# A change to a kernel

A Trainium2 kernel in Tile for eight cores. Each change is traced through the code before it is run; then its result is given, and at the end why.

## The inputs

From the reference program:

~~~python
D_MODEL = 1024
BATCH = 1
SEQ = 512
DEPTH = 2
CHUNK = 64
N_META = 16
Q_BLOCK = 128
EPS = 1e-6
N_BRANCH = 4
CONV_W = D_MODEL // 4
CONV_K = 3
MLSTM_HEADS = 4
MLSTM_HEAD_DIM = D_MODEL // 16
MLSTM_W = MLSTM_HEADS * MLSTM_HEAD_DIM
S5_GROUP_CH = 16
S5_W = D_MODEL // 4
S5_GROUPS = S5_W // S5_GROUP_CH
S5_STATE = 64
S5_DT_MIN = 1e-3
S5_DT_MAX = 1e-1
S5_C_SCALE = 0.5
MLA_HEADS = 8
MLA_NOPE = 64
MLA_ROPE = 32
MLA_V = 64
MLA_Q_LORA = 3 * D_MODEL // 8
MLA_KV_LORA = D_MODEL // 4
ROPE_THETA = 10000.0
MLA_W = MLA_HEADS * MLA_V
BRANCH_WIDTHS = (CONV_W, MLSTM_W, S5_W, MLA_W)
MIX_W = CONV_W + MLSTM_W + S5_W + MLA_W
D_FF = 4 * D_MODEL
IN_SPLITS = (
    N_BRANCH * D_MODEL,
    CONV_W, CONV_W, CONV_W,
    MLSTM_W, MLSTM_W, MLSTM_W, MLSTM_W,
    MLSTM_HEADS, MLSTM_HEADS,
    S5_W,
    MLA_Q_LORA, MLA_KV_LORA, MLA_ROPE,
)
IN_W = sum(IN_SPLITS)
kernel_name = "chunk_causal_gated_hybrid_encoder"
~~~

The reference program's inputs, by name, type and shape, before any split over the cores:

~~~text
x: bfloat16 [1, 512, 1024]
meta: bfloat16 [16, 1024]
norm_gains: bfloat16 [2, 4, 1024]
w_in: bfloat16 [2, 1024, 6824]
conv_w: bfloat16 [2, 3, 256]
mlstm_gate_b: bfloat16 [2, 8]
mlstm_norm: bfloat16 [2, 256]
s5_a_re: bfloat16 [2, 16, 64]
s5_a_im: bfloat16 [2, 16, 64]
s5_log_step: bfloat16 [2, 16]
s5_b_re: bfloat16 [2, 16, 64, 16]
s5_b_im: bfloat16 [2, 16, 64, 16]
s5_c_re: bfloat16 [2, 16, 16, 64]
s5_c_im: bfloat16 [2, 16, 16, 64]
s5_d: bfloat16 [2, 256]
s5_glu: bfloat16 [2, 256, 512]
mla_q_norm: bfloat16 [2, 384]
mla_kv_norm: bfloat16 [2, 256]
mla_w_uq: bfloat16 [2, 384, 768]
mla_w_ukv: bfloat16 [2, 256, 1024]
w_branch: bfloat16 [2, 1280, 1024]
w_out: bfloat16 [2, 1024, 1024]
mlp_w1: bfloat16 [2, 1024, 4096]
mlp_w2: bfloat16 [2, 4096, 1024]
~~~

## The kernel

This version passes the check below. Parts that the changes do not touch are left out, as marked.

~~~python
import numpy as np
import concourse.bass as bass
from concourse import mybir
F32, F16, BF = mybir.dt.float32, mybir.dt.float16, mybir.dt.bfloat16
AF = mybir.ActivationFunctionType
ALU = mybir.AluOpType
AX = mybir.AxisListType
D, T, NM, EPS = 1024, 528, 16, 1e-6
X0 = 496
SC = 96.0 ** -0.5
S5S = 64.0
TWO_PI = 6.2831845
MAGIC = 12582912.0
GROUPS = [list(range(8))]
LNEXP, SINTANH, EXPTANH = "natural_log_exp_and_others", "silu_and_others", "exp_and_others"
OFF_CB, OFF_Q, OFF_K, OFF_V, OFF_O, OFF_IF, OFF_SU, OFF_CQ, OFF_KR = 4096, 4864, 5120, 5376, 5632, 5888, 5896, 6152, 6792
def input_shard_spec():
    c = ("core_a", "core_b", "hbm")
    return {
        "x": (None, c, None), "meta": (c, None), "conv_w": (None, None, c), "mlstm_norm": (None, c),
        "s5_a_re": (None, c, None), "s5_a_im": (None, c, None), "s5_log_step": (None, c),
        "s5_b_re": (None, c, None, None), "s5_b_im": (None, c, None, None),
        "s5_c_re": (None, c, None, None), "s5_c_im": (None, c, None, None), "s5_d": (None, c),
        "mla_w_uq": (None, None, c), "mla_w_ukv": (None, None, c), "w_branch": (None, None, c),
        "mlp_w1": (None, None, c), "mlp_w2": (None, c, None),
    }
# ... lines 27 to 41 left out
    return (qcs.astype(np.float32), np.stack(own).astype(np.float32), sel, np.eye(128, dtype=np.float16),
            np.broadcast_to(np.arange(T, dtype=np.float32), (128, T)).copy())
def kernel(tc, ins, outs):
    nc = tc.nc
    class Ordered:
        def __init__(self, eng):
            self.eng = eng
        def __getattr__(self, name):
            f = getattr(self.eng, name)
            def call(*a, **k):
                return tc.keep_in_program_order(f(*a, **k))
            return call
    V, S, TE, PO, SY = (Ordered(e) for e in (nc.vector, nc.scalar, nc.tensor, nc.gpsimd, nc.sync))
    P = nc.gpsimd
# ... lines 56 to 60 left out
    with ExitStack() as st:
# ... lines 62 to 66 left out
        def big(nm):
            return pp.tile([128, 1024], F32, name=nm, tag="big", bufs=2)
        spare = pp.tile([128, 512], F32, name="spare", tag="spare")
        def warm(n):
            for _ in range(n):
                TE.matmul(spare[:], lhsT=eye[:], rhs=cosT[0][:, 0:512], start=True, stop=True)
        def small(shape, dtype, nm):
            return pp.tile(shape, dtype, name=nm, tag="sm", bufs=3)
        def ctile(shape, dtype, nm):
            return cp.tile(shape, dtype, name=nm, tag=nm)
        def atile(shape, dtype, nm, bufs=1, tag=None):
            return ap_.tile(shape, dtype, name=nm, tag=tag or nm, bufs=bufs)
        def ttile(dtype, nm, bufs=2, shape=(128, T), tag=None):
            return tp_.tile(list(shape), dtype, name=nm, tag=tag or nm, bufs=bufs)
        def act_set(name):
            S.preload_act_table_set(name)
        ACT = S.activation
        def hold_tile(t):
            tc.keep_in_program_order(P.memset(t, 0.0))
        act_set(LNEXP)
# ... lines 87 to 89 left out
        eye = ctile([128, 128], F16, "eye")
# ... lines 91 to 95 left out
        W = [dict(), dict()]
        win = ins["w_in"]
        def rows(ap, kk):
            return ap.rearrange("(k p) c -> p k c", p=128)
        def cols(l, base, n):
            return rows(win[l, :, bass.ds(base, n)], 8)
        def load_L(l):
            w = W[l]
            w["L"] = wp.tile([128, 8, 680], BF, name=f"wl{l}", tag="wl")
            for k in range(0, 8, 4):
                SY.dma_start(out=w["L"][:, k:k + 4, 0:672], in_=rows(win[l, :, OFF_CQ:OFF_CQ + 672], 8)[:, k:k + 4])
            SY.dma_start(out=w["L"][:, :, 672:680], in_=rows(win[l, :, OFF_IF:OFF_IF + 8], 8))
            w["gb"] = wp.tile([66, 8], BF, name=f"gb{l}", tag=f"gb{l}")
            SY.dma_start(out=w["gb"][:], in_=ins["mlstm_gate_b"][l].partition_broadcast(66))
        def load_A(l, hold):
            w = W[l]
            w["A"] = wp.tile([128, 8, 128], BF, name=f"wa{l}", tag=f"wa{l}")
            if hold:
                hold_tile(w["A"][0:1, 0, 0:1])
            for i, o in enumerate((OFF_SU, OFF_CB, OFF_CB + 256, OFF_CB + 512)):
                SY.dma_start(out=w["A"][:, :, 32 * i:32 * i + 32], in_=cols(l, pid * 32 + o, 32))
        def load_C(l):
            w = W[l]
            w["C"] = wp.tile([128, 8, 128], BF, name=f"wc{l}", tag=f"wc{l}")
            other = (pid + 1 - (pid % 2) * 2) * 32
            for i, (b, o) in enumerate(((pid * 32, OFF_O), (other, OFF_O), (pid * 32, OFF_V), (other, OFF_V))):
                SY.dma_start(out=w["C"][:, :, 32 * i:32 * i + 32], in_=cols(l, b + o, 32))
        def load_U(l):
            w = W[l]
            w["UKV"] = wp.tile([128, 2, 128], BF, name=f"ukv{l}", tag=f"ukv{l}")
            SY.dma_start(out=w["UKV"][:], in_=rows(ins["mla_w_ukv"][l], 2))
            w["UQ"] = wp.tile([128, 3, 128], BF, name=f"uq{l}", tag=f"uq{l}")
            uq = ins["mla_w_uq"][l].rearrange("(k p) c -> p k c", p=128)
            SY.dma_start(out=w["UQ"][:, :, 0:96], in_=uq)
            SY.dma_start(out=w["UQ"][:, :, 96:112], in_=uq[:, :, 80:96])
            SY.dma_start(out=w["UQ"][:, :, 112:128], in_=uq[:, :, 64:80])
        def load_B(l):
            w = W[l]
            w["B"] = wp.tile([128, 8, 128], BF, name=f"wb{l}", tag=f"wb{l}")
            head = (pid // 2) * 64
            SY.dma_start(out=w["B"][:, :, 0:64], in_=cols(l, head + OFF_Q, 64))
            SY.dma_start(out=w["B"][:, :, 64:128], in_=cols(l, head + OFF_K, 64))
        def load_G(l, hold):
            w = W[l]
            w["G"] = wp.tile([128, 8, 4, 128], BF, name=f"wg{l}", tag="wg")
            if hold:
                hold_tile(w["G"][0:1, 0, 0, 0:1])
            for b in range(4):
                SY.dma_start(out=w["G"][:, :, b, :], in_=cols(l, pid * 128 + b * 1024, 128))
        def load_br(l, hold):
            w = W[l]
            w["GLU"] = wp.tile([128, 2, 512], BF, name=f"glu{l}", tag="glu")
            w["BR"] = wp.tile([128, 10, 128], BF, name=f"br{l}", tag="br")
            if hold:
                hold_tile(w["GLU"][0:1, 0, 0:1])
            wb = ins["w_branch"][l]
            gl_ = ins["s5_glu"][l].rearrange("(r j c) n -> r j c n", j=2, c=16)
# ... lines 153 to 162 left out
        def load_gr(l, i):
            w = W[l]
            w[f"g{i}"] = wp.tile([66, D], BF, name=f"gr{l}{i}", tag=f"gr{i}")
            SY.dma_start(out=w[f"g{i}"][:], in_=ins["norm_gains"][l, i].partition_broadcast(66))
        def load_O(l, hold):
            w = W[l]
            w["O"] = wp.tile([128, 8, D], BF, name=f"wo{l}", tag="wo")
            if hold:
                hold_tile(w["O"][0:1, 0, 0:1])
            for c in range(2):
                SY.dma_start(out=w["O"][:, :, 512 * c:512 * c + 512], in_=rows(ins["w_out"][l], 8)[:, :, 512 * c:512 * c + 512])
            load_gr(l, 1)
        def load_ff(l, hold):
            w = W[l]
            w["1"] = wp.tile([128, 8, 512], BF, name=f"w1{l}", tag="w1")
            if hold:
                hold_tile(w["1"][0:1, 0, 0:1])
            SY.dma_start(out=w["1"][:], in_=rows(ins["mlp_w1"][l], 8))
            w["2"] = wp.tile([128, 4, D], BF, name=f"w2{l}", tag="w2")
            SY.dma_start(out=w["2"][:], in_=rows(ins["mlp_w2"][l], 4))
            load_gr(l, 3)
# ... lines 184 to 186 left out
        are = ctile([128, 2], BF, "are")
# ... lines 188 to 191 left out
        for g in range(2):
            P.dma_start(out=lst[64 * g:64 * g + 64, :], in_=ins["s5_log_step"][:, g].partition_broadcast(64))
        tau = ttile(F32, "tau_s", 1)
        P.dma_start(out=tau[:], in_=tau_d[:, :])
        epsb = ctile([128, 1], F32, "epsb")
        V.memset(epsb[:], EPS)
        lneps = ctile([64, 1], F32, "lneps")
        V.memset(lneps[:], float(np.log(EPS / 64)))
        b80 = ctile([64, 1], F32, "b80")
        V.memset(b80[:], 80.0)
        ones1 = ctile([128, 1], F32, "ones1")
        V.memset(ones1[:], 1.0)
        neg1 = ctile([1, 1], F32, "neg1")
# ... lines 205 to 220 left out
        V.memset(vv[:], 1.0)
        mv = ctile([128, 5, 128], F16, "mv")
        V.memset(mv[:], 1.0)
        mx = ctile([128, 5], F32, "mx")
        V.memset(mx[:], 0.0)
        SL = atile([128, 6, 66], F16, "SL")
# ... lines 227 to 234 left out
        e32 = ctile([66, 66], F32, "e32")
        V.tensor_copy(e32[:], eye[0:66, 0:66])
        def collect(dst, src, stream=None, **kw):
            with tc.collective(replica_groups=GROUPS, shared_outs=[dst], sems=1, stream=stream) as cc:
                (recv,) = cc.sems
                inc = cc.remote_dma_broadcast_einops(dst, src, remote_sem=recv, **kw)
                cc.wait_inc(recv, inc, acquire=[dst])
        def mm(nm_, m, terms, meta=True, wide=False):
            ps = big(nm_) if meta or wide else small([128, 512], F32, nm_)
            n = len(terms)
            for i, (lt, rx, rm) in enumerate(terms):
                ox = ps[0:m, 512:1024] if meta else ps[0:m, 0:512]
                if len(rx.shape) == 3:
                    ox = ox.rearrange("p (r t) -> p r t", r=rx.shape[1])
                TE.matmul(ox, lhsT=lt, rhs=rx, start=i == 0, stop=i == n - 1)
                if meta:
                    om = ps[0:m, X0:512]
                    if len(rm.shape) == 3:
                        om = om.rearrange("p (r t) -> p r t", r=rm.shape[1])
                    TE.matmul(om, lhsT=lt, rhs=rm, start=i == 0, stop=i == n - 1)
            return ps[:, X0:1024] if meta else ps[:, :]
        def tt(o, a, b, op, e=V):
            e.tensor_tensor(o, a, b, op)
        def rstd(rs, s0, s1, eps):
            t_ = ttile(F32, "sse", 2, (66, 1))
            n = rs.shape[0]
            V.tensor_scalar(t_[0:n], s0, eps, None, ALU.add)
            ACT(rs, s1, AF.Ln, bias=t_[0:n])
            ACT(rs, rs, AF.Exp, scale=-0.5)
        gTs = []
        def make_gT():
            gps = small([128, 74], F16, "gps")
            g16 = ctile([74, 128], F16, "g16")
            V.tensor_copy(g16[:], gain[:])
            TE.transpose(gps[:, 0:74], g16[:], eye[0:74, 0:74])
            gT = ctile([128, 74], F32, "gT")
            V.tensor_copy(gT[:], gps[:])
            gTs.append(gT)
        def norm_T(n, gc, send, lo=None):
            ssq = ttile(F32, "ssq", 2, (66, 2))
            for c in range(2):
# ... lines 276 to 322 left out
        def col():
            _n[0] += 1
            return sx[:, _n[0] - 1, :]
# ... lines 326 to 329 left out
        phs = [[ttile(F32, f"ph{l}{i}", 1, tag=(("bb", "na"), ("nM", "rt"))[l][i]) for i in range(2)] for l in range(2)]
# ... lines 331 to 346 left out
        def s5_phase(l, e):
            a, b = phs[l]
            e.tensor_scalar(a[:], tau[:], ur[:, l:l + 1], None, ALU.mult)
            e.tensor_scalar(b[:], a[:], MAGIC, MAGIC, ALU.add, ALU.subtract)
            e.tensor_tensor(b[:], a[:], b[:], ALU.subtract)
            c_ = ttile(F32, "phc", 1, tag="yc")
            e.tensor_scalar(c_[:], b[:], 0.25, None, ALU.add)
            e.tensor_scalar(a[:], c_[:], MAGIC, MAGIC, ALU.add, ALU.subtract)
            e.tensor_tensor(a[:], c_[:], a[:], ALU.subtract)
        def s5_sin0():
            ACT(sth, ur, AF.Sin, scale=TWO_PI)
            ACT(cth, t2, AF.Sin, scale=TWO_PI)
        def s5_sin(l):
            ACT(sinT[l][:], phs[l][1][:], AF.Sin, scale=TWO_PI)
            ACT(cosT[l][:], phs[l][0][:], AF.Sin, scale=TWO_PI)
        BT = ctile([32, 2, 2, 128], F16, "BT")
        CT = ctile([128, 2, 3, 32], F16, "CT")
        DG = ctile([32, 2, 32], F16, "DG")
        DC = ctile([32, 2, 3, 32], F16, "DC")
# ... lines 366 to 370 left out
        def s5_loads():
            SY.dma_start(out=bre[:], in_=ins["s5_b_re"][:, :, :, :].rearrange("l g p h -> (g p) l h"))
            SY.dma_start(out=bim[:], in_=ins["s5_b_im"][:, :, :, :].rearrange("l g p h -> (g p) l h"))
            for g in range(2):
                for i, nm in enumerate(("s5_c_re", "s5_c_im")):
                    SY.dma_start(out=cbk[16 * g:16 * g + 16, :, i, 64 * g:64 * g + 64],
                                in_=ins[nm][:, g].rearrange("l h p -> h l p"))
            SY.dma_start(out=sd[:], in_=ins["s5_d"][:, :].rearrange("l c -> c l"))
            SY.dma_start(out=cw[:], in_=ins["conv_w"][:, :, :].rearrange("l k c -> c l k"))
            SY.dma_start(out=mng[:], in_=ins["mlstm_norm"][:, :].rearrange("l c -> c l"))
        def f32c(src, nm):
            return ctile(list(src.shape), F32, nm)
# ... lines 383 to 385 left out
        def s5_b():
            e = V
            V.reciprocal(den, den)
            V.tensor_scalar(den, den, S5S, None, ALU.mult)
            tt(lbr, mag, cth, ALU.mult, e)
            e.tensor_scalar(lbr, lbr, -1.0, None, ALU.add)
            tt(lbi, mag, sth, ALU.mult, e)
            tt(ta, lbr, arf, ALU.mult, e)
            tt(tb, lbi, aif, ALU.mult, e)
            tt(ta, ta, tb, ALU.add, e)
            tt(zr_, ta, den, ALU.mult, e)
            tt(tc_, lbi, arf, ALU.mult, e)
            tt(td, lbr, aif, ALU.mult, e)
            tt(tc_, tc_, td, ALU.subtract, e)
            tt(zi_, tc_, den, ALU.mult, e)
            tw2 = ctile([128, 2, 16], F32, "tw2")
            def bc(z):
                return z.unsqueeze(2).to_broadcast([128, 2, 16])
            for i, (za, zb, op) in enumerate(((zr_, zi_, ALU.subtract), (zi_, zr_, ALU.add))):
                tt(tw[:], bre[:], bc(za), ALU.mult, e)
                tt(tw2[:], bim[:], bc(zb), ALU.mult, e)
                for g in range(2):
                    ps = slice(64 * g, 64 * g + 64)
                    tt(bbk[ps, :, i, 16 * g:16 * g + 16], tw[ps], tw2[ps], op, e)
        def s5_c():
            V.tensor_copy(sdf[:], sd[:])
            V.tensor_copy(cwf[:], cw[:])
            for l in range(2):
                for i in range(3):
                    V.tensor_scalar(DC[:, l, i, :], eye[0:32, 0:32], cwf[:, l, i:i + 1], None, ALU.mult)
            V.tensor_copy(mngf[:], mng[:])
            V.tensor_scalar(cbh[:], cbk[:], 1.0 / S5S, None, ALU.mult)
            for l in range(2):
                V.tensor_scalar(DG[:, l, :], eye[0:32, 0:32], sdf[:, l:l + 1], None, ALU.mult)
        def s5_c1():
            for l in range(2):
                cps = small([128, 64], F16, "cps")
                for i in range(2):
                    TE.transpose(cps[:, 32 * i:32 * i + 32], cbh[:, l, i, :], eye[0:32, 0:32])
                V.tensor_copy(CT[:, l, 0, :], cps[:, 0:32])
                V.tensor_scalar(CT[:, l, 1, :], cps[:, 0:32], -1.0, None, ALU.mult)
                V.tensor_scalar(CT[:, l, 2, :], cps[:, 32:64], -1.0, None, ALU.mult)
        def s5_d():
            for l in range(2):
                bp = small([32, 256], F16, "bp")
                for i in range(2):
                    TE.transpose(bp[:, 128 * i:128 * i + 128], bbk[:, l, i, :], eye[:])
                V.tensor_copy(BT[:, l, :, :], bp[:].rearrange("p (a b) -> p a b", a=2))
        qcs = ctile([128, T], F32, "qcs_s")
        sel = ctile([40, 256], F16, "sel_s")
        for l in range(2):
# ... lines 437 to 445 left out
            qT, kT = ttile(F16, "qT", 1, (98, T)), ttile(F16, "kT", 1, (98, T))
# ... lines 447 to 467 left out
            def g1(wt):
                return [(wt[:, k, :], G1[:, :, k, 0:64], G1[:, :, k, 64:66]) for k in range(8)]
            def gl(lt, s0, n, rows_=128):
                return [(lt[:, s, :], GL[0:rows_, :, s0 + s, 0:64], GL[0:rows_, :, s0 + s, 64:66]) for s in range(n)]
            psA = mm("psA", 128, g1(w["A"])) if not first else None
            LD = F32 if first else F16
# ... lines 474 to 502 left out
            for i in (1, 0):
                V.tensor_scalar(dq[i][:], idl[:], lss[:, i:i + 1], None, ALU.mult)
            lps = small([128, 6, 66], F32, "lps")
            TE.matmul(lps[0:40, 5, :], lhsT=lat[:, 640:680], rhs=idl[:], start=True, stop=True)
            for k in (3, 4, 0, 1, 2):
# ... lines 508 to 512 left out
            GL = atile([128, 8, 6, 66], F16, "GL")
            collect(GL[:], SL[:], repeat="R p k f -> S p R k f")
            if first:
                psA = mm("psA", 128, g1(w["A"]))
            SA = ttile(F16, "SA", 1)
            ACT(SA[:], psA, AF.Copy)
            if first:
                load_br(0, True)
                load_O(0, False)
# ... lines 522 to 527 left out
            YS = atile([64, T], F16, "YS")
            YM = atile([32, T], F16, "YM")
            YB = atile([64, T], F16, "YB")
            co, si = cosT[l], sinT[l]
            bu = []
            def emit_bu():
                for i in range(2):
                    ps = mm("bu", 128, [(BT[:, l, i, :], SA[0:32, NM:T], SA[0:32, 0:NM])])
                    b_ = ttile(F16, f"bu{i}", 1)
                    ACT(b_[:], ps, AF.Copy)
                    bu.append(b_)
            p1, p2, p3, p4 = (ttile(F16, f"p{i}", 1) for i in range(4))
            rs_ = []
            mb = mag[:, l:l + 1].to_broadcast([128, T])
            def emit_z(i):
                z = ttile(F16, ("zi", "zr")[i], 1)
                V.tensor_tensor_scan(z[:], mb, (p3, p1)[i][:], 0.0, ALU.mult, ALU.add)
                rs_.append(z)
            def emit_p(e):
                tt(p3[:], bu[1][:], co[:], ALU.mult, e)
                tt(p4[:], bu[0][:], si[:], ALU.mult, e)
                tt(p3[:], p3[:], p4[:], ALU.subtract, e)
                if not first:
                    emit_z(0)
                tt(p1[:], bu[0][:], co[:], ALU.mult)
                tt(p2[:], bu[1][:], si[:], ALU.mult)
                tt(p1[:], p1[:], p2[:], ALU.add)
            def emit_r():
                zi, zr = rs_
                r1, r2, r3, r4 = (ttile(F16, f"p{i}", 1) for i in range(4))
                tt(r2[:], zi[:], si[:], ALU.mult, PO)
                tt(r4[:], zi[:], co[:], ALU.mult, PO)
                tt(r1[:], zr[:], co[:], ALU.mult)
                tt(r3[:], zr[:], si[:], ALU.mult)
                rs_.extend((r1, r2, r3, r4))
            GS = atile([128, 4, T], F16, "GS")
            def emit_psy():
                r1, r2, r3, r4 = rs_[2:]
                psyx = small([128, 512], F32, "psyx")
                psym = small([128, 16], F32, "psym")
                yt = [(CT[:, l, i, :], r_[:, NM:T], r_[:, 0:NM]) for i, r_ in ((0, r1), (2, r3), (1, r2), (2, r4))]
                yt.insert(0, (DG[:, l, :], SA[0:32, NM:T], SA[0:32, 0:NM]))
                for i, (lt, rx, rm) in enumerate(yt):
                    TE.matmul(psyx[0:32, :], lhsT=lt, rhs=rx, start=i == 0, stop=i == 4)
                    TE.matmul(psym[0:32, :], lhsT=lt, rhs=rm, start=i == 0, stop=i == 4)
                ACT(YS[32:64, NM:T], psyx[0:32, :], AF.Copy, scale=0.5)
                ACT(YS[32:64, 0:NM], psym[0:32, :], AF.Copy, scale=0.5)
                collect(GS[:], YS[:], repeat="R (j c) f -> S (R c) j f", sizes=dict(j=4, c=16))
            tg = {}
            class Fill:
                def __init__(self, b):
                    self.b, self.k = b, 0
                def step(self, n):
                    for _ in range(n):
                        k = self.k
                        TE.matmul(spare.rearrange("p (r t) -> p r t", r=8), lhsT=w["G"][:, k, self.b, :], rhs=G1[:, :, k, 0:64], start=k == 0, stop=k == 7)
                        self.k += 1
                def finish(self, fn=AF.Copy, sc_=1.0):
                    assert self.k == 8
                    g_ = ttile(F16, f"tg{self.b}", 1)
                    if mt:
                        psM = small([128, 16], F32, "psfm")
                        for k in range(8):
                            TE.matmul(psM.rearrange("p (r t) -> p r t", r=8), lhsT=w["G"][:, k, self.b, :], rhs=G1[:, :, k, 64:66], start=k == 0, stop=k == 7)
                    ACT(g_[:, NM:T], spare[:], fn, scale=sc_)
                    if mt:
                        ACT(g_[:, 0:NM], psM[:], fn, scale=sc_)
                    tg[self.b] = g_
            def gate(b, fn=AF.Copy, sc_=1.0):
                psx = small([128, 512], F32, "psgx")
                psM = small([128, 16], F32, "psgm") if mt else None
                for k in range(8):
                    lt = w["G"][:, k, b, :]
                    TE.matmul(psx.rearrange("p (r t) -> p r t", r=8), lhsT=lt, rhs=G1[:, :, k, 0:64], start=k == 0, stop=k == 7)
                    if mt:
                        TE.matmul(psM.rearrange("p (r t) -> p r t", r=8), lhsT=lt, rhs=G1[:, :, k, 64:66], start=k == 0, stop=k == 7)
                g_ = ttile(F16, f"tg{b}", 1)
                ACT(g_[:, NM:T], psx[:], fn, scale=sc_)
                if mt:
                    ACT(g_[:, 0:NM], psM[:], fn, scale=sc_)
                tg[b] = g_
            if first:
                s5_b()
                s5_c()
            up = ttile(F16, "up", 1, (32, T + 2))
            V.memset(up[:, 0:2], 0.0)
            tt(up[:, 2:T + 2], SA[64:96, :], SA[96:128, :], ALU.mult)
            if not first:
                emit_bu()
            if not first:
                emit_p(V)
            psC = mm("psC", 128, g1(w["C"]))
            sg = ttile(F32, "sg", 1, (64, T), tag="sg")
            vT = ttile(F16, "vT", 1, (64, T))
            ACT(sg[:], psC[0:64], AF.Relu, bias=b80[:])
            ACT(vT[:], psC[64:128], AF.Copy)
            psV = mm("psV", 32, [(DC[:, l, i, :], up[:, NM + i:T + i], up[:, i:NM + i]) for i in range(3)])
            tt(YS[0:32, :], psV[0:32], SA[32:64, :], ALU.mult)
            if first:
                s5_c1()
                s5_d()
            psk = mm("psk", 128, gl(w["UKV"], 3, 2))
            ACT(kT[0:64, :], psk[0:64], AF.Copy)
            kvT = ttile(F16, "kvT", 1, (64, T))
            ACT(kvT[:], psk[64:128], AF.Copy)
            V.tensor_copy(kT[64:96, NM:T].rearrange("p (r t) -> p r t", r=8), GL[0:32, :, 5, 0:64])
            V.tensor_copy(kT[64:96, 0:NM].rearrange("p (r t) -> p r t", r=8), GL[0:32, :, 5, 64:66])
            psq = mm("psq", 128, gl(w["UQ"], 0, 3))
            rt = ttile(F32, "rt", 1)
            tt(rt[64:128, :], psq[64:128], qcs[64:128, :], ALU.mult)
            tt(qT[64:96, :], rt[64:96, :], rt[96:128, :], ALU.add)
            ACT(qT[0:64, :], psq[0:64], AF.Copy, scale=SC)
            fA, fB = Fill(0), Fill(3)
            fA.step(3)
            if first:
                emit_bu()
            psl = mm("psl", 128, [(sel[:, 128:256], GL[0:40, :, 5, 0:64], GL[0:40, :, 5, 64:66])])
            vps = small([128, 320], F16, "vps")
            for j in range(4):
                TE.transpose(vps[:, 64 * j:64 * j + 64], kvT[:, NM + 128 * j:NM + 128 * j + 128], eye[0:64, 0:64])
            TE.transpose(vps[0:16, 256:320], kvT[:, 0:16], eye[0:64, 0:64])
            ACT(vv[:, 0:4, 0:64], vps[:, 0:256].rearrange("p (j c) -> p j c", j=4), AF.Copy)
            ACT(vv[0:16, 4, 0:64], vps[0:16, 256:320], AF.Copy)
            fA.step(4)
            if first:
                emit_p(PO)
            ACT(sg[:], sg[:], AF.Exp, scale=-1.0, bias=b80[:])
            ACT(sg[:], sg[:], AF.Ln, bias=1.0)
            ACT(sg[:], sg[:], AF.Exp, scale=-1.0)
            psm = small([128, 5, 16], F32, "psm")
            for i in range(5):
                nq = 16 if i == 4 else 128
                qs = qT[0:96, 0:16] if i == 4 else qT[0:96, NM + 128 * i:NM + 128 * i + 128]
                TE.matmul(psm[0:nq, i, :], lhsT=qs, rhs=kT[0:96, 0:NM], start=True, stop=True)
            V.tensor_reduce(mx[:, 0:4], psm[:, 0:4, :], AX.X, ALU.max, negate=True)
            V.tensor_reduce(mx[0:16, 4:5], psm[0:16, 4, :], AX.X, ALU.max, negate=True)
            mxx = ttile(F32, "mxx", 1, (128, 4))
            for i in range(4):
                nk = 128 * (i + 1)
                pss = small([128, 512], F32, "pss")
                TE.matmul(pss[:, 0:nk], lhsT=qT[0:96, NM + 128 * i:NM + 128 * i + 128], rhs=kT[0:96, NM:NM + nk], start=True, stop=False)
                TE.matmul(pss[:, nk - 64:nk], lhsT=mrow[:], rhs=mneg[:], start=False, stop=True)
                V.tensor_reduce(mxx[:, i:i + 1], pss[:, 0:nk], AX.X, ALU.max, negate=True)
            tt(mx[:, 0:4], mx[:, 0:4], mxx[:], ALU.min)
            mxh = ttile(BF, "mxh", 1, (128, 5, 2))
            V.tensor_copy(mxh[:, :, 0], mx[:])
            tt(mxh[:, :, 1], mx[:], mxh[:, :, 0], ALU.subtract)
            psB = big("psB")
            def b_part(ks):
                for k in ks:
                    TE.matmul(psB[:, 512:1024].rearrange("p (r t) -> p r t", r=8), lhsT=w["B"][:, k, :], rhs=G1[:, :, k, 0:64], start=k == 0, stop=k == 7)
                    TE.matmul(psB[:, X0:512].rearrange("p (r t) -> p r t", r=8), lhsT=w["B"][:, k, :], rhs=G1[:, :, k, 64:66], start=k == 0, stop=k == 7)
            fA.step(1)
            fA.finish()
            b_part(range(0, 5))
            psrx = small([128, 512], F32, "psrx")
            psrm = small([128, 16], F32, "psrm")
            for i in range(4):
                TE.matmul(psrx[0:2, 128 * i:128 * i + 128], lhsT=mxh[:, i, :], rhs=eye[:], start=True, stop=True)
            TE.matmul(psrm[0:2, :], lhsT=mxh[0:16, 4, :], rhs=eye[0:16, 0:16], start=True, stop=True)
            ACT(qT[96:98, NM:T], psrx[0:2, :], AF.Copy)
            ACT(qT[96:98, 0:NM], psrm[0:2, :], AF.Copy)
            b_part(range(5, 8))
            bb = ttile(F32, "bb", 1)
            V.tensor_tensor_scan(bb[:], ones1[:].to_broadcast([128, T]), psl, 0.0, ALU.mult, ALU.add)
            psi = mm("psi", 128, [(sel[:, 0:128], GL[0:40, :, 5, 0:64], GL[0:40, :, 5, 64:66])])
            na = ttile(F32, "na", 1)
            tt(na[:], bb[:], psi, ALU.subtract)
            ndm = ttile(F32, "ndm", 1, (16, 16))
            nd = ttile(F32, "nd", 1, (128, 4, 128), tag="yc")
            ac = ttile(F32, "ac", 1, (128, 5))
            tt(nd[:], na[:, NM:T].rearrange("p (j t) -> p j t", j=4), eye[:].unsqueeze(1).to_broadcast([128, 4, 128]), ALU.mult, PO)
            tt(ndm[:], na[0:16, 0:16], eye[0:16, 0:16], ALU.mult, PO)
            nM = ttile(F32, "nM", 1)
            V.tensor_tensor_scan(nM[:], na[:], na[:], 0.0, ALU.min, ALU.min)
            V.tensor_reduce(ac[:, 0:4], nd[:], AX.X, ALU.add, negate=True)
            V.tensor_reduce(ac[0:16, 4:5], ndm[:], AX.X, ALU.add, negate=True)
            em = ttile(F32, "em", 1, (64, T))
            if first:
                emit_z(0)
            emit_z(1)
            pstm = small([128, 512], F32, "pstm")
            TE.matmul(pstm[0:16, 0:16], lhsT=kT[:, 0:NM], rhs=qT[:, 0:NM], start=True, stop=True)
            pstx = small([128, 512], F32, "pstx")
            TE.matmul(pstx[0:16, :], lhsT=kT[:, 0:NM], rhs=qT[:, NM:T], start=True, stop=True)
            pm = ttile(F16, "pm", 1, (16, T))
            ACT(pm[:, 0:NM], pstm[0:16, 0:16], AF.Exp)
            ACT(pm[:, NM:T], pstx[0:16, :], AF.Exp)
            mq, mk = ttile(F16, "mq", 1, (64, T)), ttile(F16, "mk", 1, (64, T))
            pv = []
            for j in range(4):
                n = 512 - 128 * j
                stj = small([128, 512], F32, "stj")
                TE.matmul(stj[:, 0:n], lhsT=kT[:, NM + 128 * j:NM + 128 * j + 128], rhs=qT[:, NM + 128 * j:T], start=True, stop=False)
                TE.matmul(stj[:, 0:64], lhsT=mcol[:], rhs=mneg[:], start=False, stop=True)
                pt = ttile(F16, "pt", 4, (128, 512))
                ACT(pt[:, 0:n], stj[:, 0:n], AF.Exp)
                pv.append(pt)
                if j in (1, 2):
                    fB.step(2)
                    ACT((mq, mk)[j - 1][:], psB[64 * j - 64:64 * j, X0:1024], AF.Copy, scale=(0.125, 1.0)[j - 1])
            wjs = {}
            def w_exp(j):
                nr = 16 if j == 4 else 128
                r0 = 0 if j == 4 else NM + 128 * j
                wj = ttile(F16, "wj", 4)
                ACT(wj[0:nr, 0:T - r0], nM[0:nr, r0:T], AF.Exp, bias=ac[0:nr, j:j + 1])
                wjs[j] = wj
            sc = {}
            def m_score(j):
                if j == 4:
                    pss = big("mss")
                    TE.matmul(pss[0:16, X0:512], lhsT=mk[:, 0:16], rhs=mq[:, 0:16], start=True, stop=True)
                    TE.matmul(pss[0:16, 512:1024], lhsT=mk[:, 0:16], rhs=mq[:, NM:T], start=True, stop=True)
                    sc[j] = pss[0:16, X0:1024]
                else:
                    r0 = NM + 128 * j
                    pss = small([128, 512], F32, "mss1")
                    TE.matmul(pss[:, 0:T - r0], lhsT=mk[:, r0:r0 + 128], rhs=mq[:, r0:T], start=True, stop=True)
                    sc[j] = pss[:, 0:T - r0]
            pjs = {}
            def m_w(j):
                nr = 16 if j == 4 else 128
                n = T if j == 4 else 512 - 128 * j
                wj = wjs[j]
                tt(wj[0:nr, 0:nr], wj[0:nr, 0:nr], tri[0:nr, 0:nr], ALU.min)
                pj = ttile(F16, "pj", 2)
                tt(pj[0:nr, 0:n], sc[j], wj[0:nr, 0:n], ALU.mult)
                pjs[j] = pj
            mvp = small([128, 320], F16, "mvp")
            TE.transpose(mvp[0:16, 256:320], vT[:, 0:16], eye[0:64, 0:64])
            for j in range(4):
                TE.transpose(mvp[:, 64 * j:64 * j + 64], vT[:, NM + 128 * j:NM + 128 * j + 128], eye[0:64, 0:64])
            ACT(mv[:, 0:4, 0:64], mvp[:, 0:256].rearrange("p (j c) -> p j c", j=4), AF.Copy)
            ACT(mv[0:16, 4, 0:64], mvp[0:16, 256:320], AF.Copy)
            fB.step(2)
            w_exp(4)
            w_exp(0)
            m_score(4)
            m_score(0)
            pso = big("pso")
            TE.matmul(pso[:, 512:1024], lhsT=vv[0:16, 4, :], rhs=pm[:, NM:T], start=True, stop=False)
            TE.matmul(pso[:, X0:512], lhsT=vv[0:16, 4, :], rhs=pm[:, 0:NM], start=True, stop=True)
            for j in range(4):
                TE.matmul(pso[:, 512 + 128 * j:1024], lhsT=vv[:, j, :], rhs=pv[j][:, 0:512 - 128 * j], start=False, stop=j == 3)
            m_w(4)
            m_w(0)
            emit_r()
            tt(em[:], nM[0:64, :], bb[0:64, :], ALU.subtract)
            rc = ttile(F32, "rc", 1, (64, T), tag="rt")
            ACT(rc[:], pso[64:128, X0:1024], AF.Ln)
            w_exp(1)
            ACT(rc[:], rc[:], AF.Exp, scale=-1.0)
            psn = big("psn")
            def m_acc(j):
                if j == 4:
                    TE.matmul(psn[:, X0:512], lhsT=mv[0:16, 4, :], rhs=pjs[4][0:16, 0:16], start=True, stop=True)
                    TE.matmul(psn[:, 512:1024], lhsT=mv[0:16, 4, :], rhs=pjs[4][0:16, NM:T], start=True, stop=False)
                else:
                    TE.matmul(psn[:, 512 + 128 * j:1024], lhsT=mv[:, j, :], rhs=pjs[j][:, 0:512 - 128 * j], start=False, stop=j == 3)
            m_score(1)
            m_acc(4)
            m_acc(0)
            m_score(2)
            fB.step(2)
            w_exp(2)
            m_w(1)
            w_exp(3)
            m_score(3)
            m_w(2)
            m_acc(1)
            m_w(3)
            ACT(em[:], em[:], AF.Exp, scale=2.0, bias=lneps[0:64])
            m_acc(2)
            m_acc(3)
            GB = atile([128, 4, T], F16, "GB")
            tt(YB[:], pso[0:64, X0:1024], rc[:], ALU.mult)
            collect(GB[:], YB[:], repeat="R (j c) f -> S (R c) j f", sizes=dict(j=4, c=16))
            d2 = ttile(F32, "d2", 1, (64, T), tag="na")
            ACT(d2[:], psn[64:128, X0:1024], AF.Square, scale=(EPS / 64) ** 0.5)
            hh = ttile(F32, "hh", 1, (64, T))
            tt(hh[:], psn[0:64, X0:1024], sg[:], ALU.mult)
            e2 = ttile(BF, "e2", 1, (64, T), tag="vT")
            tt(e2[:], d2[:], em[:], ALU.max)
            h2 = ttile(BF, "h2", 1, (64, T), tag="kvT")
            ACT(h2[:], hh[:], AF.Square, scale=0.125)
            emit_psy()
            pn = mm("pn", 64, [(ones64[:], h2[:, NM:T], h2[:, 0:NM]), (ones64[:], e2[:, NM:T], e2[:, 0:NM])])
            rsm = ttile(F32, "rsm", 1, (32, T), tag="yc")
            ACT(rsm[:], pn[0:32], AF.Ln)
            ACT(rsm[:], rsm[:], AF.Exp, scale=-0.5)
            act_set(SINTANH if first else EXPTANH)
            ACT(tg[0][:, x_lo:], tg[0][:, x_lo:], AF.Tanh, scale=0.5)
            fB.finish(AF.Tanh, 0.5)
            V.scalar_tensor_tensor(YM[:], hh[0:32, :], mngf[:, l:l + 1], rsm[:], ALU.mult, ALU.mult)
            if first:
                s5_phase(1, V)
            GY = atile([128, 2, T], F16, "GY")
            collect(GY[:], YM[:], stream="m", repeat="R (j c) f -> S (R c) j f", sizes=dict(j=2, c=16))
            def act(t):
                return (t[:, NM:T], t[:, 0:NM])
            ys = []
            br_in = {0: (0, [GS[:, 0, :], GS[:, 1, :]]), 1: (2, [GY[:, 0, :], GY[:, 1, :]]), 2: (4, ys),
                     3: (6, [GB[:, j, :] for j in range(4)])}
            acc = []
            MG = atile([128, 8, nt], F16, f"MG{l}", tag="MG")
            def branch(b):
                s0, ins_ = br_in[b]
                ps = mm("psb", 128, [(w["BR"][:, s0 + i, :],) + act(t_) for i, t_ in enumerate(ins_)], meta=mt)
                pb = ttile(F16, f"pb{b}", 1, tag=("bu0", "bu1", "zr", "zi")[b])
                V.scalar_tensor_tensor(pb[:, x_lo:], tg[b][:, x_lo:], 1.0, ps, ALU.add, ALU.mult)
                if len(acc) == 3:
                    a_ = acc[-1]
                    tt(MG[:, :, 0:64], pb[:, NM:T].rearrange("p (s t) -> p s t", s=8), a_[:, NM:T].rearrange("p (s t) -> p s t", s=8), ALU.add)
                    if mt:
                        tt(MG[:, :, 64:66], pb[:, 0:NM].rearrange("p (s t) -> p s t", s=8), a_[:, 0:NM].rearrange("p (s t) -> p s t", s=8), ALU.add)
                elif acc:
                    tt(pb[:, x_lo:], pb[:, x_lo:], acc[-1][:, x_lo:], ALU.add)
                acc.append(pb)
            gate(2, AF.Tanh, 0.5)
            branch(3)
            gate(1, AF.Tanh, 0.5)
            branch(0)
            for m in range(2):
                pg = mm("pgg", 128, [(w["GLU"][:, j, 256 + 128 * m:384 + 128 * m],) + act(GS[:, 2 + j, :]) for j in range(2)], meta=mt)
                pa = mm("pga", 128, [(w["GLU"][:, j, 128 * m:128 * m + 128],) + act(GS[:, 2 + j, :]) for j in range(2)], meta=mt)
                gg = ttile(F16, "gg", 2, tag="pj")
                ACT(gg[:, x_lo:], pg, AF.Tanh)
                y_ = ttile(F16, f"ys{m}", 1, tag=("mq", "mk")[m])
                V.scalar_tensor_tensor(y_[:, x_lo:], gg[:, x_lo:], 1.0, pa, ALU.add, ALU.mult)
                ys.append(y_)
            if first:
                s5_sin(1)
            act_set(LNEXP)
            branch(1)
            branch(2)
            GM = atile([128, 8, nt], F16, f"GM{l}", tag="GM")
            collect(GM[:], MG[:], rearrange="R p S f -> S p R f")
            warm(8)
            if first:
                load_G(1, True)
                load_br(1, False)
            po = [small([128, 512], F32, f"po{c}") for c in range(2)]
            for c in range(2):
                for k in range(8):
# ... lines 873 to 877 left out
            collect(G2[:], S2[:], repeat="R p k f -> S p R k f")
            warm(9)
            if first:
                load_O(1, True)
            H1 = [ttile(F16, f"H1{m}", 1, tag=f"p{m}") for m in range(4)]
            for m in range(4):
                ps = mm("ps1", 128, [(w["1"][:, k, 128 * m:128 * m + 128], G2[:, :, k, 0:64], G2[:, :, k, 64:66] if mt else None) for k in range(8)], meta=mt)
                rl = ttile(F16, "rl", 4, tag="wj")
                ACT(rl[:, x_lo:], ps, AF.Relu)
                V.tensor_tensor(H1[m][:, x_lo:], rl[:, x_lo:], rl[:, x_lo:], ALU.mult)
            GP = []
            for hf in range(2):
                P2 = atile([128, 8, 4, nt], F16, f"P2{l}{hf}", tag=("GS", "GB")[hf])
                for m in range(4):
                    mc = 512 * hf + 128 * m
                    ps = mm("ps2", 128, [(w["2"][:, k, mc:mc + 128],) + act(H1[k]) for k in range(4)], meta=mt)
                    src = ps[:, NM - x_lo:].rearrange("p (s t) -> p s t", s=8)
                    if m % 2:
                        V.tensor_copy(P2[:, :, m, 0:64], src)
                    else:
                        ACT(P2[:, :, m, 0:64], src, AF.Copy)
                    if mt:
                        V.tensor_copy(P2[:, :, m, 64:66], ps[:, 0:NM].rearrange("p (s t) -> p s t", s=8))
                G_ = atile([128, 8, 4, nt], F16, f"GP{l}{hf}", tag=("GL", "GP1")[hf])
# ... lines 902 to 910 left out
        HO = [wp.tile([64, 8, 512], BF, name=f"HO{c}", tag=("w1", "w2")[c]) for c in range(2)]
        for c in range(2):
            cs = slice(512 * c, 512 * c + 512)
            ho = ttile(BF, f"ho{c}", 1, (64, 512), tag=("nM", "bb")[c])
# ... lines 915 to 918 left out
~~~

## The check

Each version is built for the chip and then run in the instruction-level simulator with its race detector on. The run must end, and the outputs must be finite and agree with the reference within bounds. A version can fail by a data race, a semaphore race, a deadlock, NaN or inf, wrong values, a read of memory that it has not written, or a refusal by the build. The simulator fills memory that was never written with NaN and refuses most reads of bytes that still belong to an earlier tile. Tile gives a tile its slot at its first write; tiles of one tag take their slots in the order in which the code first writes them, while other ready work may be reordered; a deadlock over slots is found when the kernel is built.

## Change 1, to the kernel above

~~~diff
--- before.py
+++ after.py
@@ -195,6 +195,7 @@
         P.dma_start(out=tau[:], in_=tau_d[:, :])
         epsb = ctile([128, 1], F32, "epsb")
         V.memset(epsb[:], EPS)
+        nop = ctile([1, 1], F32, "nop")
         lneps = ctile([64, 1], F32, "lneps")
         V.memset(lneps[:], float(np.log(EPS / 64)))
         b80 = ctile([64, 1], F32, "b80")
@@ -549,29 +550,39 @@
                 tt(p3[:], p3[:], p4[:], ALU.subtract, e)
                 if not first:
                     emit_z(0)
+                    emit_r2()
                 tt(p1[:], bu[0][:], co[:], ALU.mult)
                 tt(p2[:], bu[1][:], si[:], ALU.mult)
                 tt(p1[:], p1[:], p2[:], ALU.add)
-            def emit_r():
-                zi, zr = rs_
-                r1, r2, r3, r4 = (ttile(F16, f"p{i}", 1) for i in range(4))
+            def emit_r2():
+                r2, r4 = (ttile(F16, f"p{i}", 1) for i in (2, 3))
+                zi = rs_[0]
                 tt(r2[:], zi[:], si[:], ALU.mult, PO)
                 tt(r4[:], zi[:], co[:], ALU.mult, PO)
+                rr[2], rr[4] = r2, r4
+            def emit_r1():
+                r1, r3 = (ttile(F16, f"p{i}", 1) for i in (0, 1))
+                zr = rs_[1]
                 tt(r1[:], zr[:], co[:], ALU.mult)
                 tt(r3[:], zr[:], si[:], ALU.mult)
-                rs_.extend((r1, r2, r3, r4))
+                rr[1], rr[3] = r1, r3
+            rr = {}
             GS = atile([128, 4, T], F16, "GS")
-            def emit_psy():
-                r1, r2, r3, r4 = rs_[2:]
+            psy = []
+            def psy_mm():
                 psyx = small([128, 512], F32, "psyx")
-                psym = small([128, 16], F32, "psym")
-                yt = [(CT[:, l, i, :], r_[:, NM:T], r_[:, 0:NM]) for i, r_ in ((0, r1), (2, r3), (1, r2), (2, r4))]
+                psym = small([128, 16], F32, "psym") if mt else None
+                yt = [(CT[:, l, i, :], r_[:, NM:T], r_[:, 0:NM]) for i, r_ in ((0, rr[1]), (2, rr[3]), (1, rr[2]), (2, rr[4]))]
                 yt.insert(0, (DG[:, l, :], SA[0:32, NM:T], SA[0:32, 0:NM]))
                 for i, (lt, rx, rm) in enumerate(yt):
                     TE.matmul(psyx[0:32, :], lhsT=lt, rhs=rx, start=i == 0, stop=i == 4)
-                    TE.matmul(psym[0:32, :], lhsT=lt, rhs=rm, start=i == 0, stop=i == 4)
-                ACT(YS[32:64, NM:T], psyx[0:32, :], AF.Copy, scale=0.5)
-                ACT(YS[32:64, 0:NM], psym[0:32, :], AF.Copy, scale=0.5)
+                    if mt:
+                        TE.matmul(psym[0:32, :], lhsT=lt, rhs=rm, start=i == 0, stop=i == 4)
+                psy.extend((psyx, psym))
+            def psy_out():
+                ACT(YS[32:64, NM:T], psy[0][0:32, :], AF.Copy, scale=0.5)
+                if mt:
+                    ACT(YS[32:64, 0:NM], psy[1][0:32, :], AF.Copy, scale=0.5)
                 collect(GS[:], YS[:], repeat="R (j c) f -> S (R c) j f", sizes=dict(j=4, c=16))
             tg = {}
             class Fill:
@@ -593,7 +604,7 @@
                     if mt:
                         ACT(g_[:, 0:NM], psM[:], fn, scale=sc_)
                     tg[self.b] = g_
-            def gate(b, fn=AF.Copy, sc_=1.0):
+            def gate_mm(b):
                 psx = small([128, 512], F32, "psgx")
                 psM = small([128, 16], F32, "psgm") if mt else None
                 for k in range(8):
@@ -601,17 +612,24 @@
                     TE.matmul(psx.rearrange("p (r t) -> p r t", r=8), lhsT=lt, rhs=G1[:, :, k, 0:64], start=k == 0, stop=k == 7)
                     if mt:
                         TE.matmul(psM.rearrange("p (r t) -> p r t", r=8), lhsT=lt, rhs=G1[:, :, k, 64:66], start=k == 0, stop=k == 7)
+                return b, psx, psM
+            def gate_tanh(g):
+                b, psx, psM = g
                 g_ = ttile(F16, f"tg{b}", 1)
-                ACT(g_[:, NM:T], psx[:], fn, scale=sc_)
+                ACT(g_[:, NM:T], psx[:], AF.Tanh, scale=0.5)
                 if mt:
-                    ACT(g_[:, 0:NM], psM[:], fn, scale=sc_)
+                    ACT(g_[:, 0:NM], psM[:], AF.Tanh, scale=0.5)
                 tg[b] = g_
             if first:
                 s5_b()
+                up = ttile(F16, "up", 1, (32, T + 2))
+                V.memset(up[:, 0:2], 0.0)
+                tt(up[:, 2:T + 2], SA[64:96, :], SA[96:128, :], ALU.mult)
                 s5_c()
-            up = ttile(F16, "up", 1, (32, T + 2))
-            V.memset(up[:, 0:2], 0.0)
-            tt(up[:, 2:T + 2], SA[64:96, :], SA[96:128, :], ALU.mult)
+            else:
+                up = ttile(F16, "up", 1, (32, T + 2))
+                V.memset(up[:, 0:2], 0.0)
+                tt(up[:, 2:T + 2], SA[64:96, :], SA[96:128, :], ALU.mult)
             if not first:
                 emit_bu()
             if not first:
@@ -621,11 +639,13 @@
             vT = ttile(F16, "vT", 1, (64, T))
             ACT(sg[:], psC[0:64], AF.Relu, bias=b80[:])
             ACT(vT[:], psC[64:128], AF.Copy)
+            if first:
+                warm(3)
             psV = mm("psV", 32, [(DC[:, l, i, :], up[:, NM + i:T + i], up[:, i:NM + i]) for i in range(3)])
             tt(YS[0:32, :], psV[0:32], SA[32:64, :], ALU.mult)
-            if first:
-                s5_c1()
-                s5_d()
+            if not first:
+                emit_z(1)
+                V.memset(YS[32:64, 0:NM], 0.0)
             psk = mm("psk", 128, gl(w["UKV"], 3, 2))
             ACT(kT[0:64, :], psk[0:64], AF.Copy)
             kvT = ttile(F16, "kvT", 1, (64, T))
@@ -640,6 +660,8 @@
             fA, fB = Fill(0), Fill(3)
             fA.step(3)
             if first:
+                s5_c1()
+                s5_d()
                 emit_bu()
             psl = mm("psl", 128, [(sel[:, 128:256], GL[0:40, :, 5, 0:64], GL[0:40, :, 5, 64:66])])
             vps = small([128, 320], F16, "vps")
@@ -648,7 +670,12 @@
             TE.transpose(vps[0:16, 256:320], kvT[:, 0:16], eye[0:64, 0:64])
             ACT(vv[:, 0:4, 0:64], vps[:, 0:256].rearrange("p (j c) -> p j c", j=4), AF.Copy)
             ACT(vv[0:16, 4, 0:64], vps[0:16, 256:320], AF.Copy)
-            fA.step(4)
+            mvp = small([128, 320], F16, "mvp")
+            TE.transpose(mvp[0:16, 256:320], vT[:, 0:16], eye[0:64, 0:64])
+            for j in range(4):
+                TE.transpose(mvp[:, 64 * j:64 * j + 64], vT[:, NM + 128 * j:NM + 128 * j + 128], eye[0:64, 0:64])
+            ACT(mv[:, 0:4, 0:64], mvp[:, 0:256].rearrange("p (j c) -> p j c", j=4), AF.Copy)
+            ACT(mv[0:16, 4, 0:64], mvp[0:16, 256:320], AF.Copy)
             if first:
                 emit_p(PO)
             ACT(sg[:], sg[:], AF.Exp, scale=-1.0, bias=b80[:])
@@ -667,6 +694,8 @@
                 pss = small([128, 512], F32, "pss")
                 TE.matmul(pss[:, 0:nk], lhsT=qT[0:96, NM + 128 * i:NM + 128 * i + 128], rhs=kT[0:96, NM:NM + nk], start=True, stop=False)
                 TE.matmul(pss[:, nk - 64:nk], lhsT=mrow[:], rhs=mneg[:], start=False, stop=True)
+                if i == 1:
+                    fA.step(2)
                 V.tensor_reduce(mxx[:, i:i + 1], pss[:, 0:nk], AX.X, ALU.max, negate=True)
             tt(mx[:, 0:4], mx[:, 0:4], mxx[:], ALU.min)
             mxh = ttile(BF, "mxh", 1, (128, 5, 2))
@@ -677,9 +706,9 @@
                 for k in ks:
                     TE.matmul(psB[:, 512:1024].rearrange("p (r t) -> p r t", r=8), lhsT=w["B"][:, k, :], rhs=G1[:, :, k, 0:64], start=k == 0, stop=k == 7)
                     TE.matmul(psB[:, X0:512].rearrange("p (r t) -> p r t", r=8), lhsT=w["B"][:, k, :], rhs=G1[:, :, k, 64:66], start=k == 0, stop=k == 7)
-            fA.step(1)
+            fA.step(3)
             fA.finish()
-            b_part(range(0, 5))
+            b_part(range(0, 4))
             psrx = small([128, 512], F32, "psrx")
             psrm = small([128, 16], F32, "psrm")
             for i in range(4):
@@ -687,9 +716,20 @@
             TE.matmul(psrm[0:2, :], lhsT=mxh[0:16, 4, :], rhs=eye[0:16, 0:16], start=True, stop=True)
             ACT(qT[96:98, NM:T], psrx[0:2, :], AF.Copy)
             ACT(qT[96:98, 0:NM], psrm[0:2, :], AF.Copy)
-            b_part(range(5, 8))
+            b_part(range(4, 8))
+            mq, mk = ttile(F16, "mq", 1, (64, T)), ttile(F16, "mk", 1, (64, T))
             bb = ttile(F32, "bb", 1)
             V.tensor_tensor_scan(bb[:], ones1[:].to_broadcast([128, T]), psl, 0.0, ALU.mult, ALU.add)
+            pstm = small([128, 512], F32, "pstm")
+            TE.matmul(pstm[0:16, 0:16], lhsT=kT[:, 0:NM], rhs=qT[:, 0:NM], start=True, stop=True)
+            pstx = small([128, 512], F32, "pstx")
+            TE.matmul(pstx[0:16, :], lhsT=kT[:, 0:NM], rhs=qT[:, NM:T], start=True, stop=True)
+            pm = ttile(F16, "pm", 1, (16, T))
+            ACT(pm[:, 0:NM], pstm[0:16, 0:16], AF.Exp)
+            ACT(pm[:, NM:T], pstx[0:16, :], AF.Exp)
+            if not first:
+                emit_r1()
+            V.tensor_scalar(mq[:], psB[0:64, X0:1024], 0.125, None, ALU.mult)
             psi = mm("psi", 128, [(sel[:, 0:128], GL[0:40, :, 5, 0:64], GL[0:40, :, 5, 64:66])])
             na = ttile(F32, "na", 1)
             tt(na[:], bb[:], psi, ALU.subtract)
@@ -700,20 +740,14 @@
             tt(ndm[:], na[0:16, 0:16], eye[0:16, 0:16], ALU.mult, PO)
             nM = ttile(F32, "nM", 1)
             V.tensor_tensor_scan(nM[:], na[:], na[:], 0.0, ALU.min, ALU.min)
+            em = ttile(F32, "em", 1, (64, T))
+            tt(em[:], nM[0:64, :], bb[0:64, :], ALU.subtract, PO)
             V.tensor_reduce(ac[:, 0:4], nd[:], AX.X, ALU.add, negate=True)
             V.tensor_reduce(ac[0:16, 4:5], ndm[:], AX.X, ALU.add, negate=True)
-            em = ttile(F32, "em", 1, (64, T))
             if first:
                 emit_z(0)
-            emit_z(1)
-            pstm = small([128, 512], F32, "pstm")
-            TE.matmul(pstm[0:16, 0:16], lhsT=kT[:, 0:NM], rhs=qT[:, 0:NM], start=True, stop=True)
-            pstx = small([128, 512], F32, "pstx")
-            TE.matmul(pstx[0:16, :], lhsT=kT[:, 0:NM], rhs=qT[:, NM:T], start=True, stop=True)
-            pm = ttile(F16, "pm", 1, (16, T))
-            ACT(pm[:, 0:NM], pstm[0:16, 0:16], AF.Exp)
-            ACT(pm[:, NM:T], pstx[0:16, :], AF.Exp)
-            mq, mk = ttile(F16, "mq", 1, (64, T)), ttile(F16, "mk", 1, (64, T))
+                emit_z(1)
+                emit_r2()
             pv = []
             for j in range(4):
                 n = 512 - 128 * j
@@ -725,7 +759,8 @@
                 pv.append(pt)
                 if j in (1, 2):
                     fB.step(2)
-                    ACT((mq, mk)[j - 1][:], psB[64 * j - 64:64 * j, X0:1024], AF.Copy, scale=(0.125, 1.0)[j - 1])
+                if j == 2:
+                    ACT(mk[:], psB[64:128, X0:1024], AF.Copy)
             wjs = {}
             def w_exp(j):
                 nr = 16 if j == 4 else 128
@@ -754,12 +789,6 @@
                 pj = ttile(F16, "pj", 2)
                 tt(pj[0:nr, 0:n], sc[j], wj[0:nr, 0:n], ALU.mult)
                 pjs[j] = pj
-            mvp = small([128, 320], F16, "mvp")
-            TE.transpose(mvp[0:16, 256:320], vT[:, 0:16], eye[0:64, 0:64])
-            for j in range(4):
-                TE.transpose(mvp[:, 64 * j:64 * j + 64], vT[:, NM + 128 * j:NM + 128 * j + 128], eye[0:64, 0:64])
-            ACT(mv[:, 0:4, 0:64], mvp[:, 0:256].rearrange("p (j c) -> p j c", j=4), AF.Copy)
-            ACT(mv[0:16, 4, 0:64], mvp[0:16, 256:320], AF.Copy)
             fB.step(2)
             w_exp(4)
             w_exp(0)
@@ -772,8 +801,8 @@
                 TE.matmul(pso[:, 512 + 128 * j:1024], lhsT=vv[:, j, :], rhs=pv[j][:, 0:512 - 128 * j], start=False, stop=j == 3)
             m_w(4)
             m_w(0)
-            emit_r()
-            tt(em[:], nM[0:64, :], bb[0:64, :], ALU.subtract)
+            if first:
+                emit_r1()
             rc = ttile(F32, "rc", 1, (64, T), tag="rt")
             ACT(rc[:], pso[64:128, X0:1024], AF.Ln)
             w_exp(1)
@@ -790,6 +819,8 @@
             m_acc(0)
             m_score(2)
             fB.step(2)
+            if not first:
+                psy_mm()
             w_exp(2)
             m_w(1)
             w_exp(3)
@@ -798,6 +829,8 @@
             m_acc(1)
             m_w(3)
             ACT(em[:], em[:], AF.Exp, scale=2.0, bias=lneps[0:64])
+            if not first:
+                psy_out()
             m_acc(2)
             m_acc(3)
             GB = atile([128, 4, T], F16, "GB")
@@ -811,7 +844,11 @@
             tt(e2[:], d2[:], em[:], ALU.max)
             h2 = ttile(BF, "h2", 1, (64, T), tag="kvT")
             ACT(h2[:], hh[:], AF.Square, scale=0.125)
-            emit_psy()
+            if first:
+                psy_mm()
+                psy_out()
+            else:
+                g2 = gate_mm(2)
             pn = mm("pn", 64, [(ones64[:], h2[:, NM:T], h2[:, 0:NM]), (ones64[:], e2[:, NM:T], e2[:, 0:NM])])
             rsm = ttile(F32, "rsm", 1, (32, T), tag="yc")
             ACT(rsm[:], pn[0:32], AF.Ln)
@@ -822,6 +859,7 @@
             V.scalar_tensor_tensor(YM[:], hh[0:32, :], mngf[:, l:l + 1], rsm[:], ALU.mult, ALU.mult)
             if first:
                 s5_phase(1, V)
+            hold_tile(nop[:])
             GY = atile([128, 2, T], F16, "GY")
             collect(GY[:], YM[:], stream="m", repeat="R (j c) f -> S (R c) j f", sizes=dict(j=2, c=16))
             def act(t):
@@ -844,9 +882,11 @@
                 elif acc:
                     tt(pb[:, x_lo:], pb[:, x_lo:], acc[-1][:, x_lo:], ALU.add)
                 acc.append(pb)
-            gate(2, AF.Tanh, 0.5)
+            if first:
+                g2 = gate_mm(2)
+            gate_tanh(g2)
             branch(3)
-            gate(1, AF.Tanh, 0.5)
+            gate_tanh(gate_mm(1))
             branch(0)
             for m in range(2):
                 pg = mm("pgg", 128, [(w["GLU"][:, j, 256 + 128 * m:384 + 128 * m],) + act(GS[:, 2 + j, :]) for j in range(2)], meta=mt)
~~~

### Trace

1. The diff, hunk by hunk.
   - `nop`: a [1,1] F32 tile in the constants pool.
   - `emit_r` splits into `emit_r2` (tags p2, p3, on PO) and `emit_r1` (tags p0, p1, on V). The dict `rr` replaces `rs_[2:]`.
   - `emit_psy` splits into `psy_mm` and `psy_out`; `psym` exists only under `mt`.
   - `gate` splits into `gate_mm` and `gate_tanh`.
   - `up` moves ahead of `s5_c` on the first layer.
   - `warm(3)` is added on the first layer. On the later layer, `emit_z(1)` and a memset of `YS[32:64, 0:NM]` are added.
   - `s5_c1` and `s5_d` move behind `fA.step(3)`.
   - `mvp` (tag "sm") moves to just after `vps`.
   - The fA steps become 3, 2, 3, and the `b_part` split becomes 4 + 4.
   - `pstm`, `pstx` and `pm` move before `psi`. `mq` moves to V and reads psB; `mk` stays on ACT.
   - `em` moves to PO, behind the nM scan.
   - On the later layer, `psy_mm`, `psy_out` and `gate_mm(2)` move earlier.
   - `hold_tile(nop[:])` is added before the GY collect.

2. Names. `emit_p` calls `emit_r2`, which is defined below it, and `rr = {}` stands below that. The first call is `emit_p(V)`, after all of these lines, so both are bound. `psy = []` is fresh in each layer. `rs_[0]` is zi because `emit_z(0)` always runs first: inside `emit_p` on the later layer, and directly before `emit_z(1)` on the first. `emit_r1` reads `rs_[1]`, appended by `emit_z(1)` earlier on both layers. `g2` is set before `gate_tanh(g2)` in both arms.

3. Tags p0 to p3, one slot each. p1, p2, p3, p4 hold tags p0, p1, p2, p3.
   - Later layer: p3 and p4 are written, `tt(p3[:], p3[:], p4[:], ...)` is the last use of p4, and the scan in `emit_z(0)` is the last use of p3. Then r2 takes tag p2 and r4 takes tag p3. Next, p1 and p2 are written; `emit_z(1)` is the last reader of p1. `emit_r1` comes much later and takes p0 and p1.
   - First layer: `emit_z(0)`, `emit_z(1)`, `emit_r2`, then `emit_r1`.
   - Does any r need a slot whose reader comes after it in program order? Each last reader is issued earlier, so none does. H1 takes the same tags only after `psy_mm` has read all four.
   - The coefficient pairing stays (0, r1), (2, r3), (1, r2), (2, r4), and each r has the same product as before.

4. The YS bytes on the later layer. With `mt` false, `psy_out` writes only `YS[32:64, NM:T]`, while `collect(GS[:], YS[:], ...)` sends all 528 columns. Are columns 0:16 of rows 32:64 written? `V.memset(YS[32:64, 0:NM], 0.0)` does so before the collect, and rows 0:32 come from the psV product. If `mt` held on that layer, the ACT write would simply follow the memset. The definition of `mt` is left out. On the first layer there is no memset, so `mt` must be true there. `nt`, the `66` columns of MG and `if mt:` around `MG[:, :, 64:66]` fit meta on layer 0, whose columns layer 1 needs through `G1[..., 64:66]`. The zeros reach only `branch(0)` and the GLU with `meta=mt`, whose `rm` operand is skipped when `mt` is false.

5. The spare bank. fA counts 3 + 2 (at i == 1) + 3 = 8, so `assert self.k == 8` holds; k=0 starts the group and k=7 stops it. Does anything write spare inside that group? `warm(3)` stands before `fA.step(3)`, and fB's first step is in the j loop, after `fA.finish()`. No other group shares the bank while fA is open: the `pss` matmuls between the steps go to "sm" slots, and two live PSUM tiles do not share a bank. The Trainium skill's PSUM page says a `first_mm` clears bits only in its own bank and quadrants.

   `warm(3)` reads `cosT[0]`. Is it written by then? `emit_p(PO)` on the first layer reads `co = cosT[0]`, and no printed line between `warm(3)` and that read calls `s5_sin(0)`. The left-out stretches in the layer all lie before `warm(3)`, so the write comes earlier.

6. Tag "sm", three slots, PE in program order.
   - First layer: cps, cps, bp, bp, vps, mvp, psm, pss ×4, psfm, psrx, psrm, pstm, pstx, stj ×4. Slot need of cps to mvp: bp1 waits for cps0, which V reads in `s5_c1`, issued earlier. psm waits for bp1, read by the BT copy, earlier. pss0 waits for vps, read by the two vv copies, earlier.
   - pstm waits for psfm, read in `fA.finish`. pstx waits for psrx, read by the qT[96:98] copy. stj0 waits for psrm, likewise read.
   - Later layer end: mss1(0), mss1(1), mss1(2), psyx, mss1(3), psgx, psgx. psyx waits for `m_w(0)`, already issued. mss1(3) waits for `m_w(1)`, which needs `w_exp(1)` and a "pj" slot freed by `m_acc(4)`; all of these come earlier. psgx of gate 2 waits for `m_w(2)`, earlier. psgx of gate 1 waits for psyx, read in `psy_out`.
   - First layer end: psyx, psym, psfm, psgx, psgm; psgx waits for psyx and psgm for psym, both read in `psy_out`, ahead of `gate_mm(2)`. No ring appears.

7. Tag "big", two slots: psl, psB, psi, mss, pso, psn. psi waits for psl, whose reader is the bb scan on V, issued before it. Can `emit_r1` or `mq`, now between the scan and psi, hold V? They stand behind the scan, so psi needs neither. `mq` waits for all eight `b_part` steps, issued on PE before pstm. mss waits for psB or psi; psB's last reader is the `mk` copy at j == 2, issued before `m_score(4)`. psn follows the m_score(4) product `m_w(4)`. No ring here either.

8. `V.tensor_scalar(mq[:], psB[0:64, X0:1024], 0.125, ...)`. It has one PSUM input in F32 and an SBUF output in F16, which the PSUM page of the Trainium skill permits for VectorE. The 528 columns are 496..1023, the 16 meta columns then 512, the same span as before. `mk` reads partitions 64:128 on ACT. The value is unchanged apart from engine rounding.

9. `em` on PO: `nM[0:64]` and `bb[0:64]` are SBUF tiles, so GpSimd touches no PSUM. PO order is nd, ndm, em, then r2 and r4 on the first layer. em waits for the nM scan, which needs only na. The ac reductions wait for nd and ndm, issued earlier. Does anything V-side wait on PO in reverse? `emit_z` needs p1 and p3, finished earlier. The ACT Exp over em comes later. `s5_phase(1, V)` overwrites the nM tag only after em and `w_exp(3)`.

10. `mvp` moved: vT is written by the ACT copy after psC, before the transposes. mv still holds layer 0 values when layer 1 rewrites it, but its readers `m_acc` of layer 0 are tracked accesses of the same tile. e2 takes tag "vT" afterwards. `s5_c1` needs cbh from `s5_c` and `s5_d` needs bbk from `s5_b`, both earlier; `emit_bu` follows `s5_d`, so BT is ready. `DC` comes from `s5_c` before psV.

11. The collectives. On the later layer the GS collect now precedes GB; on the first layer GB is still first. All eight cores run the same order. Each `collect` opens its own `sems=1` and waits on its own `recv`. GS's slot was last P2's in layer 0 and GB's the other P2's; each is still one tag with its own order. GS needs YS, hence r1 to r4, none of which wait on GB, so no cross-core ring is visible. `hold_tile(nop[:])` writes one word nobody reads, twice, on one engine; it waits for no data.

12. Activation sets. The moved ACT work before the switch is Copy and Exp under LNEXP. `gate_tanh` stays behind `act_set(SINTANH if first else EXPTANH)`, while only the matmuls of gate 2 move ahead of it.

13. No fault follows from the printed lines. The riskiest new access is the collect's read of `YS[32:64, 0:NM]` on the later layer, closed by the memset. The next is the reordered GS/GB pair, closed by separate semaphores and the same order on every core. The remaining doubt lies in the left-out definition of `mt` and in the collective's internals. The forecast is a pass.

Verdict before the run: it passes the check (chance of passing: 83 in 100).

### Result

The version passed the check.

## Why change 1 passed

A near version deadlocked:

~~~text
concourse.bass_interp.DeadlockException: Deadlock detected!
Tile p1_1499 (needed by I-1526, InstTensorTensor from kernel.py::52) is waiting for a slot of tag 'p1' (without tag= or offset=, a tile's tag is its name) of pool 'tmp' (bufs=1); all of that tag's slots are held by p1_1521.
Tile psl_1584 (needed by I-1585, InstMatmult from kernel.py::52) is waiting for a slot of tag 'big' of pool 'ps' (bufs=2); all of that tag's slots are held by psV_1549, psq_1570.
If the tiles on a line above must be live at the same time, raise bufs= for their tag or give some of them another tag.
[cut]
~~~

From that version to this one:

~~~diff
--- before.py
+++ after.py
@@ -556,5 +556,5 @@
                 tt(p1[:], p1[:], p2[:], ALU.add)
             def emit_r2():
-                r2, r4 = (ttile(F16, f"p{i}", 1) for i in (1, 3))
+                r2, r4 = (ttile(F16, f"p{i}", 1) for i in (2, 3))
                 zi = rs_[0]
                 tt(r2[:], zi[:], si[:], ALU.mult, PO)
@@ -562,5 +562,5 @@
                 rr[2], rr[4] = r2, r4
             def emit_r1():
-                r1, r3 = (ttile(F16, f"p{i}", 1) for i in (0, 2))
+                r1, r3 = (ttile(F16, f"p{i}", 1) for i in (0, 1))
                 zr = rs_[1]
                 tt(r1[:], zr[:], co[:], ALU.mult)
~~~

The easiest place to break is `emit_r2()`, called inside `emit_p` on the later layer between `emit_z(0)` and the writes of variables `p1` and `p2`. Variables `p1` to `p4` carry tags p0 to p3, one slot each. The line `for i in (2, 3)` gives `r2` and `r4` the slots of variables `p3` and `p4`, whose last readers are the scan in `emit_z(0)` and the subtraction before it.

The near version used `(1, 3)`, so `r2` took tag p1 before variable `p2` of that tag was written. The message says the same: in a layer of that version the printed code names two tiles p1, the variables `p2` and `r2`, and the one created first waits, so `p1_1499` is `p2` and its holder `p1_1521` is `r2`. `r2` is freed only by `psy_mm`, which needs `r1`, hence `zr`, hence the sum `p1 + p2`. V stops at `tt(p2[:], ...)`, so its later reads of psV and psq never run, and psl finds no "big" slot.

The second hunk belongs to it: with `r2` on tag p2, `r3` moves to tag p1, free after the sum. Left on p2 it would wait for `r2`, whose reader `psy_mm` also needs `r3` (not run). The rule, from the check's text and the message: a slot goes to the first write, so a single-slot tag must be finished before its next tile is written.

In the kernel before the change, `emit_r` ran after both scans.

On a chip. No chip run of this version is shown, and a pass in the simulator leaves that open.

The trace in hindsight. The forecast was right. Step 3 decided it: it followed the slots that `r2` and `r4` take on the later layer to their last readers.

Step 6 leaves out a tile on the later layer, at "psgx of gate 1 waits for psyx". With `meta=mt` false, `branch(3)` takes a "sm" tile, psb, between the gates; psyx is read in `psy_out` and mss1(3) in `m_w(3)`, both issued earlier.

Step 5 is false in "The left-out stretches in the layer all lie before `warm(3)`": lines 873 to 877, and at least the first of lines 902 to 910, lie after it. They follow the read of `co`, so the conclusion stands.

Step 4 is false in "The zeros reach only `branch(0)` and the GLU": in `R (j c) f` with c=16, rows 32:64 of YS are j = 2 and 3, and only the GLU reads `GS[:, 2 + j, :]`. `branch(0)` reads j = 0 and 1, which hold the psV product. The conclusion stands.

Steps 4 and 5 rested on left-out lines, for `mt` and for the write of `cosT[0]`. The pass settles, in the simulator, the doubts on `mt` and the collectives' order.

To carry over. When half of a group of products moves earlier than the remaining writes of the operands, check for each single-slot tag it reuses that the tile of that tag has already been written and read for the last time at the new place, and that the half left behind does not reuse the same tag.
